# A change to a kernel

A Trainium2 kernel in raw Bass. Each change is traced through the code before it is run; then its result is given, and at the end why.

## The inputs

From the reference program:

~~~python
D_MODEL = 1024
BATCH = 1
SEQ = 256
DEPTH = 1
GRID_W = 64
CTX_LEN = 256
HEAD_DIM = 64
A_HEADS = 8
A_KV_HEADS = 2
A_GROUP = A_HEADS // A_KV_HEADS
A_WIDTH = A_HEADS * HEAD_DIM
B_HEADS = 4
B_V_DIM = 2 * HEAD_DIM
B_WIDTH = B_HEADS * B_V_DIM
N_BRANCH = 2
A_Q_COLS = A_HEADS * HEAD_DIM
A_KV_COLS = A_KV_HEADS * HEAD_DIM
B_QK_COLS = B_HEADS * 2 * HEAD_DIM
IN_SPLIT = [A_Q_COLS, A_KV_COLS, A_KV_COLS, B_QK_COLS, B_QK_COLS, B_WIDTH, D_MODEL, D_MODEL]
IN_COLS = sum(IN_SPLIT)
IN_OFFSETS = [int(v) for v in np.cumsum(IN_SPLIT)[:-1]]
ROPE_THETA = 10000.0
AXIS_PAIRS = HEAD_DIM // 4
Q_BLOCK = 128
N_EXPERTS = 32
TOP_K = 4
D_EXPERT = D_MODEL
SWIGLU_LIMIT = 7.0
SWIGLU_ALPHA = 1.702
MOE_BLOCK = 128
N_MOD = 6
EPS = 1e-6
SUBLN_EPS = 1e-5
N_HEADS_SB = 8
N_HEADS_FOX = 8
N_HEADS_MOBA = 8
BRANCH_WIDTH = 8 * HEAD_DIM
N_BRANCH_2 = 3
D_FF = 4 * D_MODEL
MOBA_BLOCK = 256
MOBA_TOPK = 3
MOBA_Q_CHUNK = 32
RMS_EPS = 1e-6
NEG_INF = -1e30
FORGET_BIAS_INIT = 2.0
def setup_inputs(seed=0):
    out = dict(first_inputs(seed))
    for name, value in second_inputs(seed + 1).items():
        if name != "x":
            out[name + "_2"] = value
    return out
def setup_inputs(seed=0):
    import zlib
    import numpy as np
    out = dict(_drawn_inputs(seed))
    spreads = {}
    factors = {'norm_attn': 4.557,
     'q_norm_a': 8.0,
     'k_norm_a': 8.0,
     'q_norm_b': 6.902,
     'k_norm_b': 7.443,
     'lambda_q1': 4.374,
     'lambda_q2': 181.104,
     'lambda_k2': 4.676,
     'subln_b': 3.871,
     'router_b': 3.994,
     'b_gate': 8.0,
     'b_up': 8.0,
     'b_down': 8.0,
     'norm_mix_2': 4.473,
     'norm_mlp_2': 9.299,
     'norm_final_2': 19.997}
    for name, (base, spread) in spreads.items():
        noise = np.random.default_rng([zlib.crc32(name.encode()), seed]).standard_normal(out[name].shape)
        drawn = base * np.exp(spread * noise) if base else spread * noise
        out[name] = __import__('jax').numpy.asarray(drawn.astype(out[name].dtype))
    for name, factor in factors.items():
        out[name] = (out[name] * factor).astype(out[name].dtype)
    return out
~~~

## The kernel

This version passes the check below. Parts that the changes do not touch are left out, as marked.

~~~python
import math
from contextlib import ExitStack
import numpy as np
import concourse.bass as bass
from concourse import mybir
F32 = mybir.dt.float32
I32 = mybir.dt.int32
ALU = mybir.AluOpType
ACT = mybir.ActivationFunctionType
AX = mybir.AxisListType
P = 128
T = 256
TT = T // P
CTX = 256
D = 1024
KC = D // P
HD = 64
# ... lines 18 to 27 left out
RING = 6
RING2 = 4
CAP = 64
EG = 4
# ... lines 32 to 35 left out
W_ADA2 = (6, 7, 9, 10, 12, 13, 14, 16)
W_GATE, W_OA, W_OB, W_OUT, W_MOE = 17, 21, 22, 23, 25
# ... lines 38 to 44 left out
C_ID, C_SUF, C_STRICT, C_ULE, C_ONES, C_ADDT, C_ZERO, C_CMASK, C_NREL = (
    0, 128, 256, 384, 512, 640, 768, 896, 1024)
C_ROPEC, C_ROPES, C_IOTA, C_ROW0 = 1280, 1408, 1536, 1600
N_CONST = 1601
V_C, V_BADA, V_NA, V_NM, V_NX2, V_NM2, V_SUB = 0, 16, 64, 72, 80, 88, 96
N_VEC = 97
# ... lines 51 to 77 left out
def two_blocks(nc, t, out):
    ctx = ExitStack()
    with ctx:
        def sb(name, words, dt=F32):
            return ctx.enter_context(nc.sbuf_tensor(name, [P, words], dt))
        sems = {}
        def sem(name):
            if name not in sems:
                sems[name] = ctx.enter_context(nc.semaphore(name))
            return sems[name]
        ring = sb("ring", RING * SLOT)
        const = sb("const", N_CONST)
        vec = sb("vec", N_VEC)
# ... lines 91 to 96 left out
        stat = sb("stat", 256)
# ... lines 98 to 104 left out
        def bank(b, n=512):
            return ps_t[:, 512 * b:512 * b + n]
# ... lines 107 to 114 left out
        ident = cst(C_ID)
# ... lines 116 to 134 left out
        modp = area(19456, 1024).rearrange("p (b w) -> p b w", b=2)
        modp2 = area(13312, 1024).rearrange("p (b w) -> p b w", b=2)
# ... lines 137 to 142 left out
        mergedT = area(8704, 2048).rearrange("p (j q) -> p j q", j=KC)
# ... lines 144 to 159 left out
        def gate_fill(k):
            return 8 + k - 16 if 16 <= k < 24 else k // 2 if k < 16 and k % 2 == 0 else None
        def ada_step(s):
# ... lines 163 to 175 stand in the diff
        sigc = stat[:, 16:32]
        lam2 = stat[:, 32:34]
        lam = stat[:, 34:35]
        sub08 = stat[:, 35:36]
        nh_ss = stat[:, 36:44]
        nh_rs = stat[:, 44:52]
        modT = ctx.enter_context(nc.sbuf_tensor("modT", [P, 48, 2], F32))
        scale_a = ctx.enter_context(nc.sbuf_tensor("scale_a", [P, KC, 2], F32))
        scale_m = ctx.enter_context(nc.sbuf_tensor("scale_m", [P, KC], F32))
        nmax = stat[:, 64:96]
        lsum = stat[:, 96:128]
        linv = stat[:, 128:160]
        bss = stat[:, 160:168]
        brs = stat[:, 168:176]
        bshift = stat[:, 248:256]
# ... lines 191 to 193 left out
        xeT = area(3072, 2048).rearrange("p (j s) -> p j s", j=KC)
        hmT = area(5120, 2048).rearrange("p (j q) -> p j q", j=KC)
        rwp = area(7168, 256).rearrange("p (j e) -> p j e", j=KC)
# ... lines 197 to 284 left out
        loaded = [sem(f"block_loaded{s}") for s in range(RING)]
        X = {n: sem("x_" + n) for n in (
            "gate_read", "gate_min", "up_read", "sig_done", "act_done", "tr_done", "tr_read", "y_read",
            "comb_done", "comb_read", "s4_ready", "ws4_ready", "gather_done", "gather_read")}
# ... lines 289 to 302 left out
        def moe_loaded(k):
            s = MRING - 1 if k == ASIDE else moe_place(k) % MRING
            r = moe_ring(s)
            return sem(f"extra_loaded{s - 4}") if r is None else loaded[r]
# ... lines 307 to 315 left out
        def weight_block(q, m, last=False):
# ... lines 317 to 321 left out
        def used_count(X, u, q, m, last=False):
            return u * GROUP_BLOCKS + (X["before"] + weight_block(q, m, last) + 2)
        def wq_view(i, cols=512):
            return slot(i)[:, 0:KC * cols].rearrange("p (j n) -> p j n", j=KC)
# ... lines 326 to 330 left out
        def ov_passes(e, n, body, before=None):
# ... lines 332 to 341 left out
        def _(sp_):
            passes = [None]
            def load(i, dst, src):
# ... lines 345 to 349 left out
                elif i >= RING:
                    sp_.wait_ge(block_used, i - RING + 1)
                sp_.dma_start(dst, src).then_inc(loaded2[j % RING2] if j >= 0 else loaded[i % RING], 16)
# ... lines 353 to 372 left out
            sp_.wait_ge(block_used, W_OA - RING + 1)
            for g, half_in in ((0, sem("oa_in")), (1, loaded[W_OA % RING])):
# ... lines 375 to 379 left out
            def block_load(X, g, q, m, half, k):
                src = t[("w_gate", "w_up", "w_down")[m]][bass.ds(g * EG + q, 1), half * 512:half * 512 + 512, :]
                sp_.dma_start(moe_block(k).rearrange("p c n -> p (c n)"),
                              src.rearrange("e (p c) n -> p (e c n)", c=4)).then_inc(moe_loaded(k), 16)
            def expert_load(X, u, g, q, m, last=False):
                k = weight_block(q, m, last)
                for half in range(2):
                    sp_.wait_ge(X["used"], u * GROUP_BLOCKS + (X["before"] - MRING + k + half + 1))
# ... lines 388 to 393 left out
            def first_loads(X, u, first):
                for k in (0, 1, 2):
                    free = W_MOE - RING + k + 1 if first else u * GROUP_BLOCKS + (X["before"] - MRING + k + 2)
                    sp_.wait_ge(X["used"], free)
                    block_load(X, 0, 0, k // 2, k % 2, k)
                for k, (q, m) in ((4, (1, 0)), (6, (1, 1)), (8, (0, 2)), (10, (2, 0))):
                    for half in range(2):
# ... lines 401 to 403 left out
                        if n == 4 and first:
                            sp_.wait_ge(X["used"], W_MOE - RING + 4)
                        elif n in (7, 8) and first:
                            sp_.wait_ge(X["used"], W_MOE - RING + n - 2)
                        elif n > 8 and first:
                            sp_.wait_ge(X["used"], X["before"] - MRING + n)
                        elif not first:
                            sp_.wait_ge(X["used"], u * GROUP_BLOCKS + (X["before"] - MRING + n + 1))
# ... lines 412 to 427 left out
            for i, c0 in enumerate((1024, 0, 512, 1536, 2048, 2560, 3080, 3592, 4104)):
                load_cols(W_QKV2 + i, w_in2, c0)
# ... lines 430 to 444 left out
        def _(pool):
            pool.memset(stat[:, 240:248], -0.5)
            pool.drain()
            roots = [0]
            def inverse_root(a):
                roots[0] += 1
                pool.wait_ge(sem("mean_ready"), roots[0])
# ... lines 452 to 459 stand in the diff
            ov_passes(pool, passes_of(pool), lambda p: None)
            for i in range(TT):
                inverse_root(rstd[:, i:i + 1])
# ... lines 463 to 465 left out
        def _(act):
            act.dma_start(vec[:, :], t["vec"]).then_inc(sem("vec_in"), 16)
            act.dma_start(xres[:, 0, :], t["x"][0:P, :]).then_inc(sem("x_in0"), 16)
            act.dma_start(const[:, 0:P], t["const"][:, 0:P]).then_inc(sem("vec_in"), 16)
            act.dma_start(xres[:, 1, :], t["x"][P:2 * P, :]).then_inc(sem("x_in1"), 16)
            act.wait_ge(sem("vec_in"), 32)
            act.activation(sigc, vec[:, V_C:V_C + 16], ACT.Sigmoid).then_inc(sem("scalar_terms"), 1)
            def turned(i):
                act.wait_ge(sem("ht_tr"), 2 * i + 1)
                act.wait_ge(sem("mod_ready"), 1)
                for j in range(4):
                    act.activation(hT[:, j, P * i:P * i + P], bank(4 + 2 * (i % 2))[:, P * j:P * j + P], ACT.Copy,
                                   scale=scale_a[:, j, i // 2:i // 2 + 1]).then_inc(sem("ht_act"), 1)
            def square(i):
                act.wait_ge(sem(f"x_in{i}"), 16)
                src = xres[:, i, :] if i < 2 else ctx_in[:, i - 2, :]
                act.activation(xn4[:, i, :], src, ACT.Square, accum_out=ss[:, i:i + 1]).then_inc(sem("ss_done"), 1)
            def first_modulation(n):
                act.wait_ge(sem("ada_done"), part(n))
                act.activation(modp[:, n, 0:T], bank((0, 4)[n], T), ACT.Copy).then_inc(sem("modp_done"), 1)
            def add_shift(m, j):
                a = hT[:, j, T * m:T * m + T]
                act.activation(a, a, ACT.Identity, scale=1.0, bias=shift_t[:, j, m:m + 1]).then_inc(sem("ht_act"), 1)
# ... lines 489 to 498 left out
            act.dma_start(const[:, C_ROPEC:N_CONST], t["const"][:, C_ROPEC:N_CONST]).then_inc(sem("row_in"), 16)
            act.dma_start(row[:, :], t["row"].broadcast_to([P, N_ROW])).then_inc(sem("row_in"), 16)
            act.wait_ge(sem("modt_read"), 2)
            add_shift(0, 0)
            act.wait_ge(sem("rows_done"), 1)
            act.activation(shift_rows, bank(6, T), ACT.Copy).then_inc(sem("scalar_terms"), 1)
            for j in range(1, 4):
                add_shift(0, j)
            def modulation(n):
                act.wait_ge(sem("ada_done"), part(n))
                if n >= 6:
                    act.wait_ge(sem("modt_done"), part(n - 2))
                act.activation((modp2 if n else modp)[:, n % 2, :], bank(ada_bank(n)),
                               ACT.Copy).then_inc(sem("modp_done"), 1)
            def later_loads():
                act.dma_start(const[:, P:C_ROPEC], t["const"][:, P:C_ROPEC]).then_inc(sem("const_in"), 16)
                act.dma_start(g_attn[:, :], t["b_ada"][:, 2 * D:3 * D].broadcast_to([P, D])).then_inc(sem("small_in"), 16)
                act.dma_start(g_moe[:, :], t["b_ada"][:, 5 * D:6 * D].broadcast_to([P, D])).then_inc(sem("small_in"), 16)
                act.dma_start(wf_t[:, :], t["w_forget"]).then_inc(sem("small_in"), 16)
                act.dma_start(bshift.rearrange("p (h c) -> p h c", h=2),
                              t["b_ada"][0:1, 3 * D:4 * D].rearrange("o (h d c) -> d (o h) c", h=2, c=4)
                              ).then_inc(sem("small_in"), 16)
            def qk_out(u):
                act.wait_ge(sem("qkt_done"), u + 1)
                b = bank(4 + u % 2).rearrange("p (c q) -> p c q", c=4)
                if u < 4:
                    last = act.activation(KTA[:, P * u:P * u + P], b[:, 0, :], ACT.Copy)
                elif u < 8:
                    last = act.activation(KTB[:, :, P * (u - 4):P * (u - 3)], b, ACT.Copy)
                elif u < 10:
                    tt = u - 8
                    for g in range(2):
                        for odd in range(2):
                            last = act.activation(
                                QA[64 * g:64 * g + 64, odd:4:2, P * tt:P * tt + P],
                                b[64 * odd:64 * odd + 64, 2 * g:2 * g + 2, :], ACT.Copy, scale=HD ** -0.5)
                else:
                    tt = u - 10
                    last = act.activation(QB[:, :, P * tt:P * tt + P], b, ACT.Copy, scale=HD ** -0.5)
                last.then_inc(sem("qkt_read"), 1)
# ... lines 539 to 547 stand in the diff
                    n = P if s < 4 else 512
                    if s >= 2:
                        act.wait_ge(sem("hat_done"), s - 1)
                    act.activation(raw[:, s % 2, 0:n], b[:, 0:n], ACT.Copy)
                    last = act.activation(sq[:, s % 2, 0:n], b[:, 0:n], ACT.Square)
                    if s < 4:
                        last = act.activation(VA[:, s, :], b[:, P:2 * P], ACT.Copy)
# ... lines 555 to 559 left out
                    for j in range(4):
                        add_shift(1, j)
                    later_loads()
                if s == 4:
# ... lines 564 to 570 stand in the diff
            def exps(n):
                act.wait_ge(sem("mx_done"), n + 1)
                if n >= 4:
                    k = n - 4 if n < 20 else 16 + (n - 20) // 2
# ... lines 575 to 577 left out
            def pt_out(k):
                act.wait_ge(sem("pt_done"), k + 1)
                b = bank(4 + k % 2)
                if k < 16:
# ... lines 582 to 584 left out
                    dst = pta(2 * (c % 2) + g)[:, :, P * qt:P * qt + P]
                    b = b.rearrange("p (k q) -> p k q", k=4)
                else:
                    act.wait_ge(sem("pv_done"), max(3, k - 16 + 1))
                    dst = ptb((k - 16) % 4)
                    b = b.rearrange("p (a b q) -> p a b q", a=2, b=2)
                act.activation(dst, b, ACT.Copy).then_inc(sem("pt_read"), 1)
            def pv_out(v):
                act.wait_ge(sem("pv_done"), v + 1)
                if v < 4:
                    act.activation(yaT[:, v, :], bank(6, T), ACT.Copy).then_inc(sem("pv_read"), 1)
                else:
                    act.activation(obuf[:, v - 4, :], bank(6, P), ACT.Copy).then_inc(sem("pv_read"), 1)
# ... lines 598 to 601 left out
            for k in range(24 + 1):
# ... lines 603 to 608 left out
                if gate_fill(k) is not None and gate_fill(k) % 2 == 1:
                    s = gate_fill(k) // 2
                    act.wait_ge(sem("gate_done"), s + 1)
                    act.activation(sig[:, s, :], bank(7), ACT.Copy).then_inc(sem("gate_read"), 1)
# ... lines 613 to 625 left out
            for half in range(2):
                act.wait_ge(sem("ybt_done"), half + 1)
                act.activation(ybT[:, 2 * half:2 * half + 2, :].rearrange("p c q -> p (c q)"), bank(4 + half), ACT.Copy,
                               scale=sub08).then_inc(sem("ybt_read"), 1)
# ... lines 630 to 633 left out
            def norm_sum(dst, i, done, per):
                act.wait_ge(sem(done), per * (i + 1))
                act.activation(dst[:, i, :], xres[:, i, :], ACT.Square, accum_out=ss[:, i:i + 1]).then_inc(sem("ss_done"), 1)
            norm_sum(xn2, 0, "x1_done", 2)
            def hm_out(i, j0, j1, at, turned):
                act.wait_ge(sem("hm_tr"), turned)
                for j in range(j0, j1):
                    last = act.activation(hmT[:, j, P * i:P * i + P], at[:, P * (j % 4):P * (j % 4) + P], ACT.Copy,
                                          scale=scale_m[:, j:j + 1])
# ... lines 643 to 648 left out
            for i in range(4):
# ... lines 650 to 652 left out
                act.activation(hperm[:, i // 2, i % 2].rearrange("p c d -> p d c"),
                               bank(4 + i).rearrange("p (d c) -> p d c", c=4), ACT.Copy,
                               scale=rstd[:, i // 2:i // 2 + 1]).then_inc(sem("hp_read"), 1)
# ... lines 656 to 666 left out
            def sigmoid_out(X, it, q):
                act.wait_ge(X["gate_min"], it * EG + (q + 1))
                act.activation(sbuf_, gbuf, ACT.Sigmoid, scale=ALPHA).then_inc(X["sig_done"], 1)
            def act_out(X, it, q):
                act.wait_ge(X["tr_done"], it * 5 + (q + 1 if q < 2 else q + 2))
                act.activation(actT, bank(3).rearrange("p (c f s) -> p c f s", c=4, f=2),
                               ACT.Copy).then_inc(X["tr_read"], 1)
            def group_act(X, it, u, last):
# ... lines 675 to 679 left out
                act.activation(WST, bank(3), ACT.Copy).then_inc(X["tr_read"], 1)
# ... lines 681 to 687 left out
            def pass_act(X, it0, u0, first):
                gather_out(X, it0)
                if first:
                    act.wait_ge(sem("bd_done"), 1)
                    act.activation(wtT[0:N_EXP, :], bank(3)[0:N_EXP, 0:T], ACT.Copy).then_inc(sem("bd_read"), 1)
# ... lines 693 to 702 left out
            act.dma_start(g_attn[:, :], t["norm_final"].broadcast_to([P, D])).then_inc(sem("nf_in"), 16)
            def norm_out(i, tag, vcol):
                act.wait_ge(sem(tag + "_tr"), 2 * i + 1)
                for j in range(4):
                    last = act.activation(hT2[:, j, P * i:P * i + P], bank(4 + 2 * i)[:, P * j:P * j + P], ACT.Copy,
                                          scale=vec[:, vcol + j:vcol + j + 1])
# ... lines 709 to 733 left out
            def stick_out(p):
                act.wait_ge(sem("pv2_done"), p + 1)
                act.activation(OT[:, 0, p, :], bank(6 + p % 2, T), ACT.Copy).then_inc(sem("ot_read"), 1)
            for p in range(4):
# ... lines 738 to 742 left out
                act.activation(zs[:, 512:768].rearrange("p (h q) -> p h q", h=2), z[:, :, T:T + P],
                               ACT.Copy).then_inc(sem("z_read"), 1)
# ... lines 745 to 758 left out
            def exps2(u):
                act.wait_ge(sem("mx2_done"), u + 1)
                for qt in range(2):
                    c0, n = (0, P) if qt == 0 else (P, T)
# ... lines 763 to 766 left out
            def pt2_out(u):
# ... lines 768 to 770 left out
                act.activation(PT2[:, u % 4, :], bank(4, 384), ACT.Copy).then_inc(sem("pt2_read"), 1)
            def ot_out(v):
                act.wait_ge(sem("pv2_done"), 4 + v + 1)
                act.activation(OT[:, 1 + v // 4, v % 4, :], bank(6, T), ACT.Copy).then_inc(sem("ot_read"), 1)
            def unit_copy(u, n):
                act.wait_ge(sem("up2_done"), unit_done(u, n))
                dst = {1: unit_p1, 6: unit_u, 5: unit_v, 3: unit_out(u)[:, 0, T:2 * T]}[n]
                act.activation(dst, bank(0, T), ACT.Copy).then_inc(sem("unit_copied"), 1)
            def unit_turned(t, half):
                act.wait_ge(sem("up2_turned"), 2 * t + half + 1)
                src = bank(7 if t < 6 else 2 + half)
# ... lines 782 to 843 left out
            for s in range(16):
                act.wait_ge(sem("up2_turned"), 2 * len(TURNED) + s + 1)
                act.activation(hid[:, 2 * s:2 * s + 2, :].rearrange("p j q -> p (j q)"), bank(4 + s % 4),
                               ACT.Copy).then_inc(sem("hid_done"), 1)
# ... lines 848 to 850 left out
        def _(dve):
            roots = [0]
            def mean_square(dst, sums, n, eps):
                dve.tensor_scalar(dst, sums, 1.0 / n, eps, ALU.mult, ALU.add).then_inc(sem("mean_ready"), 1)
            def root():
                roots[0] += 1
                dve.wait_ge(sem("root_done"), roots[0])
            def inverse_rms(dst, sums, n, eps):
# ... lines 859 to 864 stand in the diff
            dve.wait_ge(sem("vec_in"), 32)
            dve.tensor_tensor(cs_t[:, :, 0:2], vec[:, V_C:V_C + 16].rearrange("p (m j) -> p j m", m=2),
                              sigc.rearrange("p (m j) -> p j m", m=2), ALU.mult).then_inc(sem("vector_terms"), 1)
            dve.tensor_scalar(sub08, vec[:, V_SUB:V_SUB + 1], 1.0 - LAM_INIT, None, ALU.mult)
            dve.tensor_reduce(stream_rows, ident.rearrange("p (g e) -> p e g", g=4)[:, 0:2, :], AX.X, ALU.add)
# ... lines 870 to 874 left out
            def normalised(i):
# ... lines 876 to 879 left out
                src = xres[:, i, :] if i < 2 else ctx_in[:, i - 2, :]
                dve.tensor_scalar(xn4[:, i, :], src, rstd[:, i:i + 1], None, ALU.mult).then_inc(sem("xn_done"), 1)
            def first_columns(n, dst):
                c0 = V_BADA + (KC, 0)[n]
                dve.wait_ge(sem("modt_done"), part(n))
                dve.tensor_tensor(dst.rearrange("p (n q) m -> p n q m", n=4),
                                  bank((2, 5)[n], T).rearrange("p (q n r) -> p n q r", q=2, n=4)[:, :, :, 0:2],
                                  vec[:, c0:c0 + KC].rearrange("p (n q) -> p n q", n=4).unsqueeze(3)
                                  .broadcast_to([P, 4, 2, 2]), ALU.add).then_inc(sem("modt_read"), 1)
# ... lines 889 to 891 left out
            first_columns(0, modT[:, 8:16, :])
            dve.scalar_tensor_tensor(scale_a[:, :, :], modT[:, 8:16, :], 1.0,
                                     vec[:, V_NA:V_NA + KC].unsqueeze(2).broadcast_to([P, KC, 2]),
# ... lines 895 to 903 left out
            for m in range(2):
                if m:
                    dve.wait_ge(sem("proj_done"), 1)
                for j in range(4, KC):
# ... lines 908 to 921 stand in the diff
                else:
                    g = (g_attn if n < 6 else g_moe)[:, 512 * (n % 2):512 * (n % 2) + 512]
                    dve.wait_ge(sem("modt_done"), part(n))
                    dve.tensor_tensor(g, bank(mod_bank(n)), g, ALU.add).then_inc(sem("modt_read"), 1)
            dve.wait_ge(sem("row_in"), 32)
            for u in range(12):
# ... lines 928 to 938 left out
                src = raw[:, u % 2, 0:n].rearrange("p (h d) -> p h d", d=HD)
                g = row[:, R_GAIN + HD * gain:R_GAIN + HD * (gain + 1)].unsqueeze(1).broadcast_to([P, nh, HD])
                a = rt1[:, 0:n].rearrange("p (h d) -> p h d", d=HD)
                b = rt2[:, 0:n].rearrange("p (h d) -> p h d", d=HD)
                dve.reduce_sum(nh_ss[:, 0:nh], sq[:, u % 2, 0:n].rearrange("p (h d) -> p h d", d=HD), AX.X)
                dve.tensor_tensor(a, src, g, ALU.mult)
                dve.drain()
                mean_square(nh_rs[:, 0:nh], nh_ss[:, 0:nh], HD, EPS)
                if tile < 2:
                    cos = cst(C_ROPEC + HD * tile, HD).unsqueeze(1).broadcast_to([P, nh, HD])
                    sin = cst(C_ROPES + HD * tile, HD)
                    for k in range(2):
                        dve.tensor_tensor(b[:, :, k:HD:2], a[:, :, 1 - k:HD:2],
                                          sin[:, k:HD:2].unsqueeze(1).broadcast_to([P, nh, HD // 2]), ALU.mult)
# ... lines 953 to 957 left out
                root()
                if u >= 2:
                    dve.wait_ge(sem("qkt_done"), u - 1)
# ... lines 961 to 970 stand in the diff
                                          for n in range(4))
                    s1, s2, s3, s4 = (vb_tokens[m][:, n] for n in range(4))
                    if m == 0:
# ... lines 974 to 986 left out
            w = wq_view(W_VB)
            b11, b12, b21, b22 = w[:, 0:4, 0:T], w[:, 0:4, T:2 * T], w[:, 4:8, 0:T], w[:, 4:8, T:2 * T]
            dve.wait_ge(loaded[W_VB % RING], 16 * (W_VB // RING + 1))
# ... lines 990 to 1000 left out
            lprod = stat[:, 176:176 + 64]
            for i in range(2):
                dve.tensor_tensor(lprod, row[:, R_LAM + HD * i:R_LAM + HD * (i + 1)],
                                  row[:, R_LAM + 2 * HD + HD * i:R_LAM + 2 * HD + HD * (i + 1)], ALU.mult)
                dve.drain()
# ... lines 1006 to 1012 stand in the diff
            modulation_out(10)
# ... lines 1014 to 1020 stand in the diff
            dve.scalar_tensor_tensor(lam, lam2[:, 0:1], LAM_INIT, lam2[:, 1:2], ALU.add, ALU.subtract)
            def maxes(n):
                dve.wait_ge(sem("sc_done"), n + 1)
                dve.reduce_max(nmax[:, n:n + 1], bank(n % 4), AX.X)
# ... lines 1025 to 1056 left out
            dve.tensor_tensor(obuf, obuf, brs.unsqueeze(2).broadcast_to([P, 8, P]), ALU.mult).then_inc(sem("on_done"), 1)
# ... lines 1058 to 1069 left out
            def norm_tile(dst, i, sums, name):
# ... lines 1071 to 1073 left out
                dve.tensor_scalar(dst[:, i, :], xres[:, i, :], rstd[:, i:i + 1], None, ALU.mult).then_inc(sem(name), 1)
# ... lines 1075 to 1163 left out
            def gate_dve(X, u, q):
                dve.wait_ge(X["used"], used_count(X, u, q, 0))
# ... lines 1166 to 1169 left out
            def up_dve(X, it, u, q):
                dve.wait_ge(X["sig_done"], it * EG + (q + 1))
                dve.tensor_tensor(tbuf, gbuf, sbuf_, ALU.mult)
                dve.wait_ge(X["used"], used_count(X, u, q, 1))
# ... lines 1174 to 1182 left out
            def y_out(X, u, q, last=False):
                dve.wait_ge(X["used"], used_count(X, u, q, 2, last))
# ... lines 1185 to 1195 left out
            def finish(X, it, u, final):
                y_out(X, u, EG - 1, True)
                for r in range(4):
# ... lines 1199 to 1201 left out
                    add = dve.tensor_tensor(xx, bank((6, 7, 4, 5)[r]), xx, ALU.add)
# ... lines 1203 to 1355 left out
            def scores2(u):
                cm = CM[:, u % 2]
                if u < 8:
                    dve.wait_ge(sem("cb_done"), u + 1)
                    for qt in range(2):
                        c0, n = (0, P) if qt == 0 else (P, T)
# ... lines 1362 to 1374 left out
                for qt in range(2):
                    c0, n = (0, P) if qt == 0 else (P, T)
                    m = cm[:, c0:c0 + n] if (u < 8 or qt) else cm[:, 2 * P:3 * P]
                    dve.tensor_tensor_reduce(out=P2[:, u % 2, c0:c0 + n], in0=bank(2 + u % 2)[:, c0:c0 + n], in1=m,
                                             scale=1.0, scalar=-3.0e38, op0=ALU.add, op1=ALU.max,
# ... lines 1380 to 1383 left out
            def normalise2(u):
# ... lines 1385 to 1388 left out
                for qt in range(2):
                    c0, n = (0, P) if qt == 0 else (P, T)
# ... lines 1391 to 1393 left out
            def unit_part(u, n):
# ... lines 1395 to 1397 left out
                dst, add = {2: (c[:, 0, 0:T], unit_p1), 7: (c[:, 1, T:2 * T], unit_v), 4: (c[:, 1, 0:T], unit_u)}[n]
                dve.tensor_tensor(dst, bank(1, T), add, ALU.add).then_inc(sem("up2_read"), 1)
# ... lines 1400 to 1564 left out
        def _(pe):
            def ready(i):
                j = i - W_QKV2
                if j >= 0:
                    pe.wait_ge(loaded2[j % RING2], 16 * (j // RING2 + 1))
                else:
                    pe.wait_ge(loaded[i % RING], 16 * (i // RING + 1))
            owed = [False]
            used_now = [block_used]
            def used():
                owed[0] = True
            def tell_used(first):
                if owed[0]:
                    first.then_inc(used_now[0], 1)
                owed[0] = False
            def product(dst, terms):
                for k, (a, b) in enumerate(terms):
                    last = pe.matmul(dst, a, b, start=k == 0, stop=k == len(terms) - 1)
                    if k == 0 and len(terms) > 1:
                        tell_used(last)
                return last
            def ada_first(n, i):
                ready(W_ADA1 + 2 * n + i)
                w = w4_view(W_ADA1 + 2 * n + i)
                for c in range(4):
                    for g in range(4):
                        last = pe.matmul(bank((0, 4)[n], T)[32 * g:32 * g + 32, :], cs_t[:, 4 * i + c, :],
                                         w[:, c, T * g:T * g + T], start=i == 0 and c == 0, stop=i == 1 and c == 3)
                        tell_used(last)
                if i == 1:
                    last.then_inc(sem("ada_done"), 1)
                used()
            def first_turn(n):
                pe.wait_ge(sem("modp_done"), part(n))
# ... lines 1599 to 1633 stand in the diff
                    pe.wait_ge(sem("ht_act"), 4 * (i - 1))
                    pe.wait_ge(sem("ht_dve"), 4 * (i - 1))
                for j in range(KC):
                    last = pe.transpose(bank(4 + 2 * (i % 2) + j // 4)[:, P * (j % 4):P * (j % 4) + P],
                                        xn4[:, i, P * j:P * j + P], ident)
# ... lines 1639 to 1642 left out
            w_kva = wq_view(W_KVA, T)
            chunks = [j // 2 + 4 * (j % 2) for j in range(KC)]
            def kva_part(tile, some):
                for j in some:
                    pe.wait_ge(sem("ht_dve" if j >= 4 else "ht_act"), 4 * tile + j % 4 + 1)
                    tell_used(pe.matmul(bank(tile, T), hT[:, j, P * tile:P * tile + P], w_kva[:, j, :],
# ... lines 1649 to 1654 left out
            ready(W_KVA)
# ... lines 1656 to 1659 left out
            pe.wait_ge(sem("modt_read"), 1)
# ... lines 1661 to 1667 left out
            pe.wait_ge(sem("modt_read"), 2)
# ... lines 1669 to 1675 left out
            for tile in range(4):
                m = tile // 2
                last = pe.matmul(bank(tile, T), stream_rows[:, m:m + 1].broadcast_to([P, P]), shift_rows, start=False,
                                 stop=True)
                last.then_inc(sem("proj_done"), 1)
            def qk_transpose(u):
# ... lines 1682 to 1684 left out
                for c in range(1 if u < 4 else 4):
                    last = pe.transpose(bank(4 + u % 2)[:, P * c:P * c + P], hat[:, u % 2, P * c:P * c + P], ident)
# ... lines 1687 to 1691 left out
            def values(n, m):
                j0, tile, source = {1: (0, 0, None), 2: (4, 0, None), 3: (4, 1, 3), 4: (4, 1, None),
                                    5: (0, 1, 0), 6: (0, 0, 1), 7: (0, 0, 2)}[n]
                w = wq_view(W_VB)
                b = {1: w[:, 0:4, 0:T], 2: w[:, 4:8, 0:T], 3: w[:, 4:8, T:2 * T], 4: vb_t4, 5: w[:, 0:4, T:2 * T],
                     6: vb_t2, 7: vb_t3}[n]
                c0 = T * m + P * tile
                a = hT[:, j0:j0 + 4, c0:c0 + P] if source is None else vb_tokens[m][:, source]
                if n in (1, 2):
                    pe.wait_ge(sem("proj_read"), 8 + 2 * m + n)
                    ready(W_VB)
# ... lines 1703 to 1708 left out
                for j in range(4):
                    last = pe.matmul(bank(2 * m + (n in (2, 7, 4)), T), a[:, j, :], b[:, j, :],
                                     start=n in (1, 2, 7) and j == 0, stop=j == 3, skip_group_check=n not in (1, 2, 7))
                    if j == 0:
                        tell_used(last)
# ... lines 1714 to 1726 stand in the diff
                pe.wait_ge(sem("proj_read"), s - 3)
                dst = bank(s % 4)
                i, cols, tile = steps[s]
                ready(i)
                w = wq_view(i, cols)
                if s in (4, 6):
                    for n, j in enumerate(chunks):
                        shifted(tile // 2, j)
                        last = pe.matmul(dst[:, 0:cols], hT[:, j, P * tile:P * tile + P], w[:, j, :], start=n == 0,
                                         stop=n == KC - 1)
                        tell_used(last)
                else:
                    last = product(dst[:, 0:cols], [(hT[:, j, P * tile:P * tile + P], w[:, j, :]) for j in chunks])
# ... lines 1740 to 1747 stand in the diff
                s, c = h // 2, h % 2
                i, c0 = W_GATE + s // 2, T * (s % 2) + P * c
                if c == 0 and s:
                    pe.wait_ge(sem("gate_read"), s)
                ready(i)
                w = wq_view(i)
                last = product(bank(7)[:, T * c:T * c + T], [(w[:, j, c0:c0 + P], hT[:, j, 0:T]) for j in range(KC)])
                if h % 4 == 3:
# ... lines 1756 to 1762 stand in the diff
                for r in range(2):
                    rows = slice(64 * r, 64 * r + 64)
                    if n < 16:
# ... lines 1766 to 1773 left out
            pe.wait_ge(sem("qkt_read"), 12)
            pe.wait_ge(sem("proj_read"), 20)
            pe.wait_ge(sem("vb_added"), 6)
# ... lines 1777 to 1783 stand in the diff
                if c:
                    pe.wait_ge(sem("pv_read"), c)
                for kc in range(4):
# ... lines 1787 to 1797 left out
            for k in range(24 + 1):
# ... lines 1799 to 1801 left out
                if gate_fill(k) is not None:
                    gate_half(gate_fill(k))
                if k < 24:
                    pe.wait_ge(sem("pn_done"), k + 1)
                    pe.wait_ge(sem("modt_read"), part(11))
# ... lines 1807 to 1809 left out
                    for kc in range(4):
                        last = pe.transpose(bank(4 + k % 2)[:, P * kc:P * kc + P],
                                            prob[:, n % 4, P * kc:P * kc + P], ident)
# ... lines 1813 to 1817 left out
            def branch_product(base, i, src, s, name):
                w = w4_view(i)
                for c in range(2):
                    c0 = T * s + P * c
# ... lines 1822 to 1887 left out
            product(bank(0)[:, 0:N_EXP], [(hmT[:, j, 0:P], rw[:, j, :]) for j in range(KC)]).then_inc(sem("logit_done"), 1)
# ... lines 1889 to 1923 left out
            def halves(X, u, q, m, dst, stationary, last=False, between=None):
                for half in range(2):
# ... lines 1926 to 1935 left out
                    mm.then_inc(X["used"], 1)
# ... lines 1937 to 2160 left out
            def weighted2(v):
# ... lines 2162 to 2169 left out
                for kc in range(2):
                    for hh in range(2):
                        h = 2 * (v % 4) + hh
                        pt = PT2[:, (2 * v + hh) % 4, :]
                        dst = bank(6, T)[64 * hh:64 * hh + 64, :]
# ... lines 2175 to 2177 left out
            def unit_product(u, n):
# ... lines 2179 to 2200 left out
                dst = bank(0 if n in (1, 6, 5, 3) else 1, T)
# ... lines 2202 to 2382 left out
def launch_arrays(inp):
    a = lambda n: np.asarray(inp[n])
    parts = lambda v: v.reshape(-1, P).T
    vec = np.concatenate([parts(a("c")[0]), parts(a("c_ctx")), parts(a("b_ada")[0]), parts(a("norm_attn")[0]),
# ... lines 2387 to 2415 left out
~~~

## The check

Each version is built for the chip and then run in the instruction-level simulator with its race detector on. The run must end, and the outputs must be finite and agree with the reference within bounds. A version can fail by a data race, a semaphore race, a deadlock, NaN or inf, wrong values, a read of memory that it has not written, or a refusal by the build. The simulator fills memory that was never written with NaN and refuses most reads of bytes that still belong to an earlier tile.

## Change 1, to the kernel above

~~~diff
--- before.py
+++ after.py
@@ -163,13 +163,13 @@
             return {8: 4, 9: 5, 10: 6, 11: 7, 12: 8, 13: 9, 14: 10}.get(s)
         def part(n):
             return n - 1 if n >= 4 else n + 1
-        def ada_bank(n):
-            return 6 if n else 0
         def mod_bank(n):
             return 2 if n == 0 else 7 if n < 11 else 5
         shift_t = area(5120, KC * 32).rearrange("p (j m) -> p j m", j=KC)
         shift_rows = area(5376, T)
         stream_rows = stat[:, 52:54]
+        ada_sum = modp2
+        one = stat[:, 54:55]
         cs_t = rw_t[:, :].rearrange("p (j m) -> p j m", j=KC)
         ss = stat[:, 0:8]
         rstd = stat[:, 8:16]
@@ -452,8 +452,21 @@
                 pool.tensor_tensor(a, a, stat[:, 240:240 + a.shape[1]], ALU.pow).then_inc(sem("root_done"), 1)
             for i in range(4):
                 inverse_root(rstd[:, i:i + 1])
+            def ada_half(n):
+                acc, w = ada_sum[:, n % 2, :], wq_view(W_ADA2[n - 4])
+                pool.wait_ge(sem("modp_done"), part(n))
+                if n >= 6:
+                    pool.wait_ge(sem("modt_done"), part(n - 2))
+                for j in range(1, 4):
+                    last = pool.tensor_tensor(acc, acc if j > 1 else w[:, 0, :], w[:, j, :], ALU.add)
+                    if j < 3:
+                        pool.drain()
+                last.then_inc(sem("ada_half"), 1)
             for u in range(12):
                 inverse_root(nh_rs[:, 0:2 if u < 4 else 8])
+                if u >= 5:
+                    ada_half(u - 1)
+            ada_half(11)
             inverse_root(brs)
             for i in range(TT):
                 inverse_root(rstd[:, i:i + 1])
@@ -539,9 +552,14 @@
             def vb_copy(n, m):
                 act.wait_ge(sem("proj_done"), 12 + VB_ORDER.index((n, m)) + 1)
                 act.activation(vb_quarter(n, m), bank(2 * m, T), ACT.Copy).then_inc(sem("proj_read"), 1)
+            def ada_products(n):
+                i = W_ADA2[n - 4]
+                act.wait_ge(loaded[i % RING], 16 * (i // RING + 1))
+                w = wq_view(i)
+                for j in range(4):
+                    last = act.activation(w[:, j, :], w[:, j, :], ACT.Copy, scale=cs_t[:, j, 0:1])
+                last.then_inc(sem("modp_done"), 1)
             for s in range(15):
-                if ada_step(s) is not None:
-                    modulation(ada_step(s))
                 b = bank(s % 4)
                 if s < 12:
                     act.wait_ge(sem("proj_done"), s + 1)
@@ -564,7 +582,9 @@
                     qk_out(0)
                 if 4 <= s < 15:
                     qk_out(s - 3)
-            modulation(11)
+                if 4 <= s < 12:
+                    ada_products(s)
+            act.wait_ge(sem("ada_done"), part(11))
             act.dma_start(rw_t[:, :], t["router_w"]).then_inc(sem("rw_in"), 16)
             act.wait_ge(sem("vector_terms"), 2)
             act.activation(lam2, lam2, ACT.Exp).then_inc(sem("scalar_terms"), 1)
@@ -859,6 +879,7 @@
                 mean_square(dst, sums, n, eps)
                 root()
             dve.memset(cs_t, 0.0)
+            dve.memset(one, 1.0)
             dve.memset(shift_t, 0.0)
             dve.drain()
             dve.wait_ge(sem("scalar_terms"), 1)
@@ -908,14 +929,19 @@
                     a = hT[:, j, T * m:T * m + T]
                     dve.tensor_scalar(a, a, shift_t[:, j, m:m + 1], None, ALU.add).then_inc(sem("ht_dve"), 1)
             def add_bias(c0, n):
-                dve.tensor_tensor(modT[:, c0:c0 + n, :], modT[:, c0:c0 + n, :],
-                                  vec[:, V_BADA + c0:V_BADA + c0 + n].unsqueeze(2).broadcast_to([P, n, 2]), ALU.add)
+                dve.tensor_tensor(modT[:, c0:c0 + n, 0], modT[:, c0:c0 + n, 0], vec[:, V_BADA + c0:V_BADA + c0 + n], ALU.add)
                 dve.drain()
             def mod_columns(n):
                 dve.wait_ge(sem("modt_done"), part(n))
-                dve.tensor_reduce(modT[:, 4 * n:4 * n + 4, :],
-                                  bank(mod_bank(n)).rearrange("p (q g m) -> p q g m", q=4, g=4)[:, :, :, 0:2]
-                                  .rearrange("p q g m -> p q m g"), AX.X, ALU.add).then_inc(sem("modt_read"), 1)
+                dve.tensor_copy(modT[:, 4 * n:4 * n + 4, 0], bank(mod_bank(n), 4)).then_inc(sem("modt_read"), 1)
+            def ada_rest(n):
+                w, acc = wq_view(W_ADA2[n - 4]), ada_sum[:, n % 2, :]
+                dve.wait_ge(sem("ada_half"), n - 3)
+                for j in range(4, KC):
+                    last = dve.scalar_tensor_tensor(acc, w[:, j, :], cs_t[:, j, 0:1], acc, ALU.mult, ALU.add)
+                    if j < KC - 1:
+                        dve.drain()
+                last.then_inc(sem("ada_done"), 1)
             def modulation_out(n):
                 if 6 <= n < 10:
                     mod_columns(n)
@@ -961,10 +987,12 @@
                 dve.tensor_tensor(hat[:, u % 2, 0:n].rearrange("p (h d) -> p h d", d=HD), a,
                                   nh_rs[:, 0:nh].unsqueeze(2).broadcast_to([P, nh, HD]),
                                   ALU.mult).then_inc(sem("hat_done"), 1)
-                if u == 8:
+                if u == 7:
                     dve.wait_ge(sem("small_in"), 64)
-                if ada_step(u) is not None:
-                    modulation_out(ada_step(u))
+                if u >= 7:
+                    modulation_out(u - 3)
+                if u >= 5:
+                    ada_rest(u - 1)
                 if u in (5, 6):
                     m = u - 5
                     a11, a12, a21, a22 = (hT[:, 4 * (n % 2):4 * (n % 2) + 4, T * m + P * (n // 2):T * m + P * (n // 2) + P]
@@ -1006,7 +1034,7 @@
                 dve.reduce_sum(lam2[:, i:i + 1], lprod, AX.X)
                 dve.drain()
             dve.sem_inc(sem("vector_terms"), 1)
-            modulation_out(8)
+            ada_rest(11)
             modulation_out(9)
             for n, m in VB_SUMS[2:6]:
                 vb_add(n, m)
@@ -1014,7 +1042,7 @@
             modulation_out(11)
             dve.drain()
             add_bias(32, 8)
-            dve.tensor_tensor(modT[:, 24:32, :], modT[:, 24:32, :], bshift.unsqueeze(2).broadcast_to([P, KC, 2]), ALU.add)
+            dve.tensor_tensor(modT[:, 24:32, 0], modT[:, 24:32, 0], bshift, ALU.add)
             dve.scalar_tensor_tensor(scale_m[:, :], modT[:, 32:40, 0], 1.0, vec[:, V_NM:V_NM + KC],
                                      ALU.add, ALU.mult).then_inc(sem("modm_ready"), 1)
             dve.wait_ge(sem("scalar_terms"), 3)
@@ -1599,35 +1627,25 @@
                 for q in range(2):
                     last = pe.transpose(bank((2, 5)[n])[:, P * q:P * q + P], modp[:, n, P * q:P * q + P], ident)
                 last.then_inc(sem("modt_done"), 1)
-            def ada(n, i):
-                ready(i)
-                if n > 4:
-                    pe.wait_ge(sem("modp_done"), part(n - 1))
-                w = wq_view(i)
-                for c in range(2):
-                    for g in range(4):
-                        last = pe.matmul(bank(ada_bank(n))[32 * g:32 * g + 32, :], cs_t[:, 2 * g + c, :],
-                                         w[:, 2 * g + c, :], start=c == 0, stop=c == 1)
-                        tell_used(last)
-                last.then_inc(sem("ada_done"), 1)
-                used()
-            def mod_transpose(n):
-                pe.wait_ge(sem("modp_done"), part(n))
+            def mod_sums(n):
+                pe.wait_ge(sem("ada_done"), part(n))
                 if n > 4:
                     pe.wait_ge(sem("modt_read"), part(n - 1))
-                src = (modp2 if n else modp)[:, n % 2, :]
-                for q in range(4):
-                    last = pe.transpose(bank(mod_bank(n))[:, P * q:P * q + P],
-                                        src[:, q:512:4] if n in (6, 7) else src[:, P * q:P * q + P], ident)
+                src, dst = ada_sum[:, n % 2, :], bank(mod_bank(n))
+                if 6 <= n < 10:
+                    for q in range(4):
+                        last = pe.matmul(dst[:, q:q + 1], src[:, q:512:4] if n in (6, 7) else src[:, P * q:P * q + P], one,
+                                         start=True, stop=True)
+                        if q == 0:
+                            tell_used(last)
+                else:
+                    for q in range(2):
+                        last = pe.matmul(dst[:, T * q:T * q + T], one.broadcast_to([P, P]), src[:, T * q:T * q + T],
+                                         start=True, stop=True)
+                        if q == 0:
+                            tell_used(last)
                 last.then_inc(sem("modt_done"), 1)
-            def mod_rows(n):
-                pe.wait_ge(sem("modp_done"), part(n))
-                if n > 4:
-                    pe.wait_ge(sem("modt_read"), part(n - 1))
-                else:
-                    pe.wait_ge(sem("row_in"), 32)
-                pe.matmul(bank(mod_bank(n)), const[:, C_ROW0:C_ROW0 + 1].broadcast_to([P, P]), modp2[:, n % 2, :],
-                          start=True, stop=True).then_inc(sem("modt_done"), 1)
+                used()
             def xn_transpose(i):
                 pe.wait_ge(sem("xn_done"), i + 1)
                 if i >= 2:
@@ -1714,13 +1732,12 @@
                 last.then_inc(sem("proj_done"), 1)
             for s in range(4, 15):
                 if ada_step(s) is not None:
-                    ada(ada_step(s), W_ADA2[ada_step(s) - 4])
+                    mod_sums(ada_step(s))
                 if s >= 12:
                     for n, m in (VB_ORDER[0:4], VB_ORDER[4:8], VB_ORDER[8:14])[s - 12]:
                         values(n, m)
                     if s == 14:
                         used()
-                    (mod_transpose if 6 <= ada_step(s) < 10 else mod_rows)(ada_step(s))
                     if s < 14:
                         qk_transpose(s - 2)
                     continue
@@ -1740,8 +1757,6 @@
                 if s == 11 or steps[s + 1][0] != i:
                     used()
                 last.then_inc(sem("proj_done"), 1)
-                if ada_step(s) is not None:
-                    (mod_transpose if 6 <= ada_step(s) < 10 else mod_rows)(ada_step(s))
                 for u in {4: (0, 1), 5: (2, 3)}.get(s, (s - 2,)):
                     qk_transpose(u)
             def gate_half(h):
@@ -1756,7 +1771,6 @@
                     used()
                 if c == 1:
                     last.then_inc(sem("gate_done"), 1)
-            ada(11, W_ADA2[7])
             def scores_pair(n):
                 if n >= 4:
                     pe.wait_ge(sem("ex_done"), n - 2)
@@ -1777,7 +1791,7 @@
             for n in (0, 2):
                 scores_pair(n)
             issued = 4
-            mod_rows(11)
+            mod_sums(11)
             pe.wait_ge(sem("modt_read"), part(10))
             def weighted_a(c):
                 pe.wait_ge(sem("pt_read"), 4 * c + 4)
~~~

### Trace

1. The hunks, in order.
- Definitions: `ada_bank` goes; `ada_sum` names `modp2` (area 13312, 1024 words); `one` is `stat[:, 54:55]`.
- Pool: `ada_half(n)` for n=4..11, adding slot pieces into `ada_sum`.
- ACT: `modulation(n)` calls go; `ada_products(n)` scales pieces 0..3 of the slot in place. The `rw_t` load waits for `ada_done`.
- DVE: memset of `one`; `add_bias` and `mod_columns` keep only column 0; `ada_rest(n)` adds pieces 4..7. `modulation_out(n)` moves to u=n+3, and the bshift add narrows.
- PE: `ada`, `mod_transpose`, `mod_rows` go; `mod_sums(n)` writes bank 7 (n<11) or 5.

2. Arithmetic. Is every piece counted once? ACT makes `w[:, j, :]` times `cs_t[:, j, 0:1]` for j=0..3. Pool at j=1 writes `w0+w1`, then adds w2 and w3. DVE adds `w[:, j, :]*cs_t[:, j, 0:1]` for j=4..7. That is eight chunks, the same pairing as `cs_t[:, 2*g+c, :]` with `w[:, 2*g+c, :]`. Column 0 of `cs_t` is the first of `(m j)` in `vec`, the `c` vector. What remains is the partition sum.

3. PE sum. For n=6..9, `matmul(dst[:, q:q+1], src..., one)` gives out[m] = sum over k of src[k, 4m+q] (n=6,7) or src[k, 128q+m] (n=8,9). These are the column selections of the removed transposes. `tensor_copy(modT[:, 4n:4n+4, 0], bank(7, 4))` reads four written columns. For n=4,5,10,11 the stationary `one.broadcast_to([P, P])` puts the column sum on all partitions, in halves of 256, within one 2 KiB bank. Each matmul has start=True. The Trainium skill's PSUM page says that such a matmul clears bits over the bank but leaves data; nothing here accumulates afterwards, so earlier columns survive.

4. Column 1 of `modT`. It is not written for n≥6. Printed readers are `add_bias`, the bshift add and `scale_m`, all on index 0. `first_columns` still fills 8..15 for both streams. Readers in the omitted lines cannot be checked.

5. Semaphore values. `part`: n=0,1 give 1,2 and n=4..11 give 3..10. `ada_done` gets 2 increments from PE, then DVE in order. `modp_done` gets 2 from `first_modulation`, then ACT. `ada_half` for n=4 is value 1 = n-3; n=11 is 8. `modt_read` order on DVE is 4..8 at u=7..11, then 9, 10, 11. All match. The PE and DVE increments of `ada_done` are ordered, since DVE waits for `modt_done` of both early parts, which follow them.

6. Ring bookkeeping. Does `used()` twice lose an increment? Step 8: `mod_sums(4)` owes block 6, told by the product. Step 9: block 7 told by the product, then block 8 owed, told by `mod_sums(6)` at q=0. Step 10: block 9 told by the product. Step 11: block 10 told by the product, block 11 owed, told by `mod_sums(8)`. Steps 12 and 13: told by `values`. Step 14: block 14 told by `values`, block 15 owed and told no later than `mod_sums(11)`; block 16 is told by a later product. None is lost.

7. Can ACT block on a load? Load i waits for `block_used >= i-5`. n=4, s=4: block 6 needs 1. n=7: block 10 needs 5, told in the work of step 4. n=8, s=8: block 12 needs 7; block 6 is told in step 8's product, and ACT has already waited `proj_done` 9. n=9: block 13 needs 8, told in step 9. n=10: block 14 needs 9, told at step 10. n=11: block 16 needs 11; block 10 is told in step 11's product, and `proj_done` 12 precedes. No cycle here.

8. Pool sits between roots, so each DVE root waits behind `ada_half`. First: root u=6 follows half(4), needing ACT s=4 only. Middle: root u=8 follows half(6), needing `modt_done` 3, PE step 8. That needs `ada_done` 3 (DVE u=5) and the transpose of u=5, both earlier. Root u=9 follows half(7): `modt_done` 4, step 9, needs `modt_read` 3 (u=7) and hat 7. Root u=11 follows half(9): `modt_done` 6, step 11, needs `modt_read` 5 (u=9), `ada_done` 6 (u=8), hat 9. All earlier.

9. DVE's own waits. u=7 `modulation_out(4)` needs PE step 8, after the transpose of u=5. u=11 `modulation_out(8)` needs step 12: `ada_done` 7 (u=9), `modt_read` 6 (u=10), transpose of u=9. `ada_rest(11)` needs half(11), `modt_done` 8, at the start of step 13; that needs `modt_read` 7 (u=11) and `ada_done` 8 (u=10). The former `modulation_out(9)` waited for a later point of that same step. Step 14 needs `modt_read` 8, given by `modulation_out(9)`. `mod_sums(11)` needs 9, `modulation_out(10)`. ACT's `ada_done` 10 wait is met by `ada_rest(11)`, which comes after DVE's `vector_terms` and waits for nothing ACT does later. No cycle found.

10. Data order. The slot is loaded, then ACT writes (`loaded`), Pool reads after `modp_done`, DVE reads after `ada_half`, PE waits `ada_done`, and `block_used` rides on a later matmul. Reload is therefore ordered after all readers. Pool and DVE drain between dependent adds; for DVE the Vector page warns that the implicit flush is not a visibility fence. Half(n≥6) waits `modt_done` of n-2, so PE has read that half of `ada_sum`.

11. Other buffers. `rw_t` is overwritten after `ada_done` 10, past every `cs_t` reader; ACT's own reads precede half(11). `one` is memset before `vector_terms`, long before step 8. `g_attn` at u=7 has `wait_ge(sem("small_in"), 64)`, and all four DMAs are issued by `later_loads`, before ACT's s=4 code. Bank 7 at step 8: the earlier hT transposes there were read before `ht_dve`, which `kva_part` waited on. Bank 5 for n=11 follows `qkt_read` 12.

12. Is area 13312 free at half(4), earlier than the old write in step 8? ACT s=4 has passed `proj_done` 5, so the xn transposes and the kva work are finished. The lines naming other users of that area are left out; printed `stat` views end at 54 and resume at 64.

13. Legality. Pool operands are SBUF only. DVE reads one PSUM operand in `tensor_copy` and all-SBUF operands in `ada_rest`. Matmul sources are SBUF fp32 into PSUM. The [P,1] scale is a legal pointer operand.

14. No fault follows from the printed lines. The riskiest access is the earlier Pool write of `ada_sum`, ordered by `pool.wait_ge(sem("modp_done"), part(n))` behind ACT s=4; reuse is closed by the `modt_done` wait. The residual risk is an unseen overlap there. The forecast is a pass.

Verdict before the run: it passes the check (chance of passing: 79 in 100).

### Result

The version passed the check.

## Why change 1 passed

A near version deadlocked:

~~~text
DeadlockException: Deadlock detected!
simulate(): machine quiescent with 14 timeline(s) still parked — deadlock:
  Core 0: PE waits for DVE, DVE waits for PL, PL waits for PE.
  The program has branches, so an instruction said to be still to come may never run.
  Core 0: PE is stuck at I-4830 (Matmult, kernel.py:1643): modt_read (Sem153) is 2 and must be >= 3. DVE I-2285 (TensorTensor, kernel.py:950) would add 1, but comes 3 instructions after I-2281, where DVE is stuck; 7 more instructions would add to it.
[cut]
~~~

From that version to this one:

~~~diff
--- before.py
+++ after.py
@@ -465,6 +465,7 @@
             for u in range(12):
                 inverse_root(nh_rs[:, 0:2 if u < 4 else 8])
-                if u >= 4:
-                    ada_half(u)
+                if u >= 5:
+                    ada_half(u - 1)
+            ada_half(11)
             inverse_root(brs)
             for i in range(TT):
@@ -987,8 +988,8 @@
                                   nh_rs[:, 0:nh].unsqueeze(2).broadcast_to([P, nh, HD]),
                                   ALU.mult).then_inc(sem("hat_done"), 1)
-                if u == 8:
+                if u == 7:
                     dve.wait_ge(sem("small_in"), 64)
-                if ada_step(u) is not None:
-                    modulation_out(ada_step(u))
+                if u >= 7:
+                    modulation_out(u - 3)
                 if u >= 5:
                     ada_rest(u - 1)
@@ -1035,5 +1036,4 @@
             dve.sem_inc(sem("vector_terms"), 1)
             ada_rest(11)
-            modulation_out(8)
             modulation_out(9)
             for n, m in VB_SUMS[2:6]:
~~~

The place most easily broken is the ring of waits between Pool, DVE and PE. Pool serves each root DVE needs, and between roots runs `ada_half(n)`, which for n >= 6 waits `modt_done` >= `part(n - 2)`.

In the near version `ada_half(u)` ran after root u, so `ada_half(7)` stood before root 8. It needs `modt_done` 4, from `mod_sums(5)`. That waits `modt_read` >= 3, which `modulation_out(4)` gives. DVE reached that call only at u == 8, after root 8. The message shows this ring: PE holds `modt_read` at 2 and needs 3, DVE waits for PL, PL for PE. The parked waits are likely root 8 on DVE and `ada_half(7)` on Pool, since the message prints neither value.

In the passing version `ada_half(u - 1)` puts `ada_half(7)` after root 8, and `modulation_out(u - 3)` gives `modt_read` 3 at u == 7. Root 8 now stands behind `ada_half(6)`, which needs `modt_done` 3 from PE step 8. That step needs `ada_done` 3 from u == 5 and no `modt_read`. Whether either edit alone would do is not run.

The deciding rule comes from the code: no Pool wait ahead of root u may depend on a DVE increment issued after root u. The message confirms the ring.

The trace in hindsight. The forecast was right. Step 8 decided it, with step 9 for DVE's own waits: it traced root 8 to `modt_done` 3, root 9 to `modt_done` 4 and `modt_read` 3 from u=7, and root 11 to `modt_done` 6. The recount agrees. Steps 6 and 7 rest partly on the left-out `steps` list and early load lines; steps 4 and 12 say that other readers of `modT` and users of area 13312 are left out. The pass settles these for the simulated run, not for the chip. Step 14 named the `ada_sum` write as the riskiest access, while the near run shows the root order was the tighter place.

To carry over. When work with its own waits is put between the roots Pool serves for DVE, list for each root the waits of the Pool work ahead of it and check that every DVE increment they lead back to is issued before DVE asks for that root.
